# A change to a kernel

A Trainium2 kernel in Tile. Each change is traced through the code before it is run; then its result is given, and at the end why.

## The reference

~~~python
import math
import jax, jax.numpy as jnp
from jax import lax
import numpy as np
D_MODEL = 1024
BATCH = 1
SEQ = 2048
DEPTH = 1
MIX_WIDTH = D_MODEL
ATTN_WIDTH = MIX_WIDTH // 2
HEAD_DIM = 64
N_HEADS = ATTN_WIDTH // HEAD_DIM
SSM_WIDTH = MIX_WIDTH - ATTN_WIDTH
SSM_GROUP = 16
N_SSM_GROUPS = SSM_WIDTH // SSM_GROUP
STATE_DIM = 64
Q_BLOCK = 128
D_FF = ((8 * D_MODEL // 3 + 127) // 128) * 128
CONV_WIDTH = 3
IN_COLS = 3 * ATTN_WIDTH + N_HEADS + SSM_WIDTH
N_MOD = 6
EPS = 1e-6
NEG_INF = -1e30
kernel_name = "fox_s5_hymba_convffn_adaln"
def rmsnorm(x, g):
    x32 = x.astype(jnp.float32)
    y = x32 * lax.rsqrt(jnp.mean(x32 * x32, axis=-1, keepdims=True) + EPS)
    return (y * g.astype(jnp.float32)).astype(x.dtype)
def forgetting_attention(q, k, v, log_f):
    bsz, seq, nh, dh = q.shape
    nb = seq // Q_BLOCK
    cum = jnp.cumsum(log_f, axis=1).transpose(0, 2, 1)
    q_blocks = q.reshape(bsz, nb, Q_BLOCK, nh, dh).transpose(1, 0, 2, 3, 4)
    cum_blocks = cum.reshape(bsz, nh, nb, Q_BLOCK).transpose(2, 0, 1, 3)
    kpos = jnp.arange(seq)
    scale = dh ** -0.5
    def one_block(args):
        q_i, cum_i, i = args
        qpos = i * Q_BLOCK + jnp.arange(Q_BLOCK)
        s = jnp.einsum('bqhd,bkhd->bhqk', q_i, k,
                       preferred_element_type=jnp.float32) * scale
        s = s + cum_i[..., :, None] - cum[:, :, None, :]
        mask = kpos[None, :] <= qpos[:, None]
        s = jnp.where(mask, s, NEG_INF)
        p = jax.nn.softmax(s, axis=-1)
        return jnp.einsum('bhqk,bkhd->bqhd', p.astype(v.dtype), v)
    out = lax.map(one_block, (q_blocks, cum_blocks, jnp.arange(nb)))
    return out.transpose(1, 0, 2, 3, 4).reshape(bsz, seq, nh * dh)
def _scan_op(e1, e2):
    a1, b1 = e1
    a2, b2 = e2
    return a1 * a2, a2 * b1 + b2
def s5_ssm(u, a_re, a_im, log_dt, b_re, b_im, c_re, c_im, d_skip, w_glu, b_glu):
    bsz, seq, _ = u.shape
    f32 = jnp.float32
    ug = u.astype(f32).reshape(bsz, seq, N_SSM_GROUPS, SSM_GROUP)
    lam = lax.complex(a_re.astype(f32), a_im.astype(f32))
    dt = jnp.exp(log_dt.astype(f32))[:, None]
    lam_bar = jnp.exp(lam * dt)
    b_mat = lax.complex(b_re.astype(f32), b_im.astype(f32))
    b_bar = ((lam_bar - 1.0) / lam)[:, :, None] * b_mat
    bu = jnp.einsum('bsgc,gpc->bsgp', ug.astype(jnp.complex64), b_bar)
    a = jnp.broadcast_to(lam_bar, (1, seq) + lam_bar.shape)
    _, h = lax.associative_scan(_scan_op, (a, bu), axis=1)
    c_mat = lax.complex(c_re.astype(f32), c_im.astype(f32))
    y = jnp.real(jnp.einsum('bsgp,gcp->bsgc', h, c_mat)) + d_skip.astype(f32) * ug
    z = jax.nn.gelu(y)
    gate = jnp.einsum('bsgc,gcd->bsgd', z, w_glu.astype(f32)) + b_glu.astype(f32)
    out = z * jax.nn.sigmoid(gate)
    return out.reshape(bsz, seq, SSM_WIDTH).astype(u.dtype)
def causal_dwconv(h, w, b):
    ch = h.shape[-1]
    y = lax.conv_general_dilated(h, w.astype(h.dtype)[:, None, :], window_strides=(1,),
                                 padding=[(CONV_WIDTH - 1, 0)],
                                 dimension_numbers=('NWC', 'WIO', 'NWC'),
                                 feature_group_count=ch)
    return y + b.astype(h.dtype)
def setup_inputs(seed: int = 0) -> dict:
    key = jax.random.key(seed)
    ks = jax.random.split(key, 26)
    f32 = jnp.float32
    nrm = lambda k, shp, s: jax.random.normal(k, shp, f32) * s
    L, D, G, P, C = DEPTH, D_MODEL, N_SSM_GROUPS, STATE_DIM, SSM_GROUP
    a_im_base = math.pi * jnp.arange(P, dtype=f32)
    return {
        "x": nrm(ks[0], (BATCH, SEQ, D), 1.0),
        "c": nrm(ks[1], (BATCH, D), 1.0),
        "w_ada": nrm(ks[2], (L, D, N_MOD * D), 0.5 * D ** -0.5),
        "b_ada": nrm(ks[3], (L, N_MOD * D), 0.02),
        "g_mix": 1.0 + nrm(ks[4], (L, D), 0.02),
        "w_in": nrm(ks[5], (L, D, IN_COLS), D ** -0.5),
        "b_fgate": 3.0 + nrm(ks[6], (L, N_HEADS), 0.5),
        "a_re": -0.5 + nrm(ks[7], (L, G, P), 0.01),
        "a_im": a_im_base + nrm(ks[8], (L, G, P), 0.01),
        "log_dt": jax.random.uniform(ks[9], (L, G), f32, math.log(1e-3), math.log(1e-1)),
        "ssm_b_re": nrm(ks[10], (L, G, P, C), (2 * C) ** -0.5),
        "ssm_b_im": nrm(ks[11], (L, G, P, C), (2 * C) ** -0.5),
        "ssm_c_re": nrm(ks[12], (L, G, C, P), (2 * P) ** -0.5),
        "ssm_c_im": nrm(ks[13], (L, G, C, P), (2 * P) ** -0.5),
        "d_skip": nrm(ks[14], (L, G, C), 1.0),
        "w_glu": nrm(ks[15], (L, G, C, C), C ** -0.5),
        "b_glu": nrm(ks[16], (L, G, C), 0.02),
        "g_attn_out": 1.0 + nrm(ks[17], (L, ATTN_WIDTH), 0.02),
        "g_ssm_out": 1.0 + nrm(ks[18], (L, SSM_WIDTH), 0.02),
        "w_out": nrm(ks[19], (L, MIX_WIDTH, D), MIX_WIDTH ** -0.5),
        "g_ffn": 1.0 + nrm(ks[20], (L, D), 0.02),
        "w_up": nrm(ks[21], (L, D, 2 * D_FF), D ** -0.5),
        "conv_w": nrm(ks[22], (L, CONV_WIDTH, D_FF), CONV_WIDTH ** -0.5),
        "conv_b": nrm(ks[23], (L, D_FF), 0.02),
        "w_down": nrm(ks[24], (L, D_FF, D), D_FF ** -0.5),
        "g_final": 1.0 + nrm(ks[25], (D,), 0.02),
    }
def reference(x, c, w_ada, b_ada, g_mix, w_in, b_fgate, a_re, a_im, log_dt,
              ssm_b_re, ssm_b_im, ssm_c_re, ssm_c_im, d_skip, w_glu, b_glu,
              g_attn_out, g_ssm_out, w_out, g_ffn, w_up, conv_w, conv_b, w_down,
              g_final):
    bsz, seq, _ = x.shape
    silu_c = jax.nn.silu(c)
    for l in range(DEPTH):
        mod = (silu_c @ w_ada[l] + b_ada[l])[:, None, :]
        sh_m, sc_m, gt_m, sh_f, sc_f, gt_f = jnp.split(mod, N_MOD, axis=-1)
        h = rmsnorm(x, g_mix[l]) * (1.0 + sc_m) + sh_m
        proj = h @ w_in[l]
        q, k, v, f_logit, u = jnp.split(
            proj, [ATTN_WIDTH, 2 * ATTN_WIDTH, 3 * ATTN_WIDTH, 3 * ATTN_WIDTH + N_HEADS], axis=-1)
        q = q.reshape(bsz, seq, N_HEADS, HEAD_DIM)
        k = k.reshape(bsz, seq, N_HEADS, HEAD_DIM)
        v = v.reshape(bsz, seq, N_HEADS, HEAD_DIM)
        log_f = jax.nn.log_sigmoid(f_logit.astype(jnp.float32) + b_fgate[l].astype(jnp.float32))
        attn = rmsnorm(forgetting_attention(q, k, v, log_f), g_attn_out[l])
        ssm = rmsnorm(s5_ssm(u, a_re[l], a_im[l], log_dt[l], ssm_b_re[l], ssm_b_im[l],
                             ssm_c_re[l], ssm_c_im[l], d_skip[l], w_glu[l], b_glu[l]),
                      g_ssm_out[l])
        mix = jnp.concatenate([attn, ssm], axis=-1) @ w_out[l]
        x = x + gt_m * mix
        h = rmsnorm(x, g_ffn[l]) * (1.0 + sc_f) + sh_f
        gate_pre, val = jnp.split(h @ w_up[l], 2, axis=-1)
        gate_pre = causal_dwconv(gate_pre, conv_w[l], conv_b[l])
        y = (jax.nn.silu(gate_pre) * val) @ w_down[l]
        x = x + gt_f * y
    return rmsnorm(x, g_final)
_drawn_inputs = setup_inputs
def setup_inputs(seed=0):
    import zlib
    import numpy as np
    out = dict(_drawn_inputs(seed))
    spreads = {}
    factors = {'g_mix': 8.0,
     'a_re': 64.0,
     'a_im': 27.464,
     'log_dt': 34.68,
     'ssm_b_re': 37.496,
     'ssm_b_im': 41.488,
     'ssm_c_re': 35.288,
     'ssm_c_im': 40.336,
     'b_glu': 8.0,
     'g_attn_out': 25.982,
     'g_ssm_out': 24.509,
     'g_ffn': 8.0,
     'conv_b': 23.362,
     'g_final': 7.878}
    for name, (base, spread) in spreads.items():
        noise = np.random.default_rng([zlib.crc32(name.encode()), seed]).standard_normal(out[name].shape)
        drawn = base * np.exp(spread * noise) if base else spread * noise
        out[name] = __import__('jax').numpy.asarray(drawn.astype(out[name].dtype))
    for name, factor in factors.items():
        out[name] = (out[name] * factor).astype(out[name].dtype)
    return out
~~~

## The kernel

This version passes the check below. Parts that the changes do not touch are left out, as marked.

~~~python
import itertools
import math
from contextlib import ExitStack, contextmanager
import numpy as np
import concourse.bass as bass
import concourse.tile as tile
from concourse import mybir
from concourse.masks import make_identity
from concourse._compat import with_exitstack
F32 = mybir.dt.float32
F32R = mybir.dt.float32r
BF16 = mybir.dt.bfloat16
I32 = mybir.dt.int32
AF = mybir.ActivationFunctionType
ALU = mybir.AluOpType
AX = mybir.AxisListType
PSUM = bass.MemoryType.PSUM
DRAM = bass.MemoryType.DRAM
P = 128
# ... lines 20 to 22 left out
NB = 4
# ... lines 24 to 27 left out
DFF = 2816
NFF = DFF // P
EPS = 1e-6
NEG = -1e30
WSLOT = 1056
RSQRT_MAGIC = float(0x5F3759DF)
MAGIC = 12582912.0
FFG = (6, 6, 5, 5)
XB = 6
OPD = 2
RT = 1
ATB = 1
HOOK = 5
EACH = 1
LEAD = 4
NSC = 2
RING = 6
RINGL = 12
NHP = 9
ROOM = NHP + RING + RINGL
STEP = 3
FIRST = (0, 1)
LAST = (18, 19, 20, 21)
JOINT = ((1, 2), (3, 4, 5), (6, 7, 8))
KINDS = ("b11", "b21", "t1", "t2", "b22", "t3", "t4")
def _in_slots():
    out = []
    for cc, (c0, n) in enumerate(((1024, 256), (1280, 256), (1536, 264), (1800, 256))):
        for kh in range(2):
            out.append((c0, n, kh * 4, 4))
    return out
class Weights:
    def __init__(self, nc, pool, flat, dram):
        self.nc, self.pool, self.flat, self.dram = nc, pool, flat, dram
        self.kept = {}
    def raw(self, off, n, raw=None):
        if raw is None:
            raw = self.pool.tile([P, WSLOT], F32, name="w_raw", tag="w_raw", bufs=2)
        src = self.flat[off : off + P * n].rearrange("(p n) -> p n", p=P)
        self.last = self.nc.sync.dma_start(raw[:, :n], src)
        return raw
    def split(self, raw, n, hi=None, lo=None):
        nc = self.nc
        if hi is None:
            hi = self.pool.tile([P, 1024], F32R, name="w_hi", tag="w_hi", bufs=3)
            lo = self.pool.tile([P, 1024], F32R, name="w_lo", tag="w_lo", bufs=3)
        nc.scalar.copy(hi[:, :n], raw[:, :n])
        nc.vector.tensor_tensor(out=lo[:, :n], in0=raw[:, :n], in1=hi[:, :n].bitcast(F32), op=ALU.subtract)
        return hi, lo
    def split_parts(self, raws):
        hi = self.pool.tile([P, 1024], F32R, name="w_hi", tag="w_hi", bufs=3)
        lo = self.pool.tile([P, 1024], F32R, name="w_lo", tag="w_lo", bufs=3)
        for j, raw in enumerate(raws):
            self.split(raw, 512, hi[:, j * 512 : (j + 1) * 512], lo[:, j * 512 : (j + 1) * 512])
        return hi, lo
    def load(self, off, n, hi, lo):
        self.split(self.raw(off, n), n, hi, lo)
    def get(self, off, n):
        return self.split(self.raw(off, n), n)
    def get_kept(self, off, n):
        low = self.kept.get(off)
        if low is None:
            hi, lo = self.get(off, n)
            self.kept[off] = self.dram.tile([P, n], F32, name=f"wlo{off}")
            self.nc.sync.dma_start(self.kept[off], lo[:, :n].bitcast(F32))
            return hi, lo
        raw = self.raw(off, n)
        hi = self.pool.tile([P, 1024], F32R, name="w_hi", tag="w_hi", bufs=3)
        lo = self.pool.tile([P, 1024], F32R, name="w_lo", tag="w_lo", bufs=3)
        self.nc.sync.dma_start(lo[:, :n].bitcast(F32), low)
        self.nc.scalar.copy(hi[:, :n], raw[:, :n])
        return hi, lo
@with_exitstack
def hybrid_layer(ctx, tc, x, c_t, w_ada, b_col, gains, w_flat, bf_row, a_re, a_im, log_dt,
                 sb_re, sb_im, sc_re, sc_im, dskip, glu, bglu, conv, out):
    nc = tc.nc
    V, A, G, T, Q = nc.vector, nc.scalar, nc.gpsimd, nc.tensor, nc.sync
    const = ctx.enter_context(tc.tile_pool(name="const", bufs=1))
    wpool = ctx.enter_context(tc.tile_pool(name="w", bufs=2))
    small = ctx.enter_context(tc.tile_pool(name="small", bufs=4))
    dram = ctx.enter_context(tc.tile_pool(name="scratch", bufs=1, space=DRAM))
    mark = [None]
    @contextmanager
    def behind(ins=None):
        with tc.high_priority(), tc.issue_after((ins or mark[0]).ins):
            yield
    weights = Weights(nc, wpool, w_flat, dram)
    ident = const.tile([P, P], F32, name="ident")
    make_identity(nc, ident)
    identb = const.tile([P, P], BF16, name="identb")
    V.tensor_copy(identb, ident)
    ones = const.tile([P, 1], F32, name="ones")
    G.memset(ones, 1.0)
    sel = const.tile([P, 2], F32, name="sel")
# ... lines 122 to 137 stand in the diff
    Q.dma_start(bcol, b_col)
    ct = const.tile([P, 8], F32, name="ct")
    Q.dma_start(ct, c_t)
    mod = {k: const.tile([P, 8], F32, name=f"mod_{k}") for k in ("gm", "sm", "tm", "gf", "sf", "tf")}
    ss_att = const.tile([P, 4 * NB], F32, name="ss_att")
# ... lines 143 to 154 stand in the diff
            V.scalar_tensor_tensor(out=r, in0=t, scalar=1.5, in1=y, op0=ALU.add, op1=ALU.mult)
            y = r
        return y
    sil = const.tile([P, 8], F32, name="sil")
    A.activation(sil, ct, AF.Tanh, scale=0.5)
    V.tensor_scalar(out=sil, in0=sil, scalar1=1.0, scalar2=0.5, op0=ALU.add, op1=ALU.mult)
    V.tensor_tensor(out=sil, in0=sil, in1=ct, op=ALU.mult)
    def dt(name, shape):
        return dram.tile(shape, F32, name=name)
    qb_d = [dt(f"qb{b}", [H, 2, 64, TB]) for b in range(NB)]
    kb_d = [dt(f"kb{b}", [H, 2, 64, TB]) for b in range(NB)]
    cum_d = dt("cum", [2, H, S])
    v_d = [dt(f"v{b}", [4, P, H, 2, 64]) for b in range(NB)]
    u_d = dt("u_d", [S, 512])
    f_d = {b: dt(f"f{b}", [KT, P, TB]) for b in (2, 3)}
    att_d = [dt(f"att{b}", [4, P, TB]) for b in range(NB)]
    ssm_d = [dt(f"ssm{b}", [TB, 512]) for b in range(NB)]
    tab_d = [dt(f"tab{q}", [4, P, 1024]) for q in range(4)]
    tt_d = [dt(f"tt{q}", [8, P, P]) for q in range(4)]
    x1_d = {b: [dt(f"x1_{b}_{d}", [P, TB]) for d in range(8)] for b in (2, 3)}
    act_d = {i: dt(f"act{i}", [2, P, 2, TB]) for i in FIRST + LAST}
    op_d = {j: {k: dt(f"op{j}{k}", [P, 2, TB]) for k in KINDS} for js in JOINT for j in js}
    off = 0
    vfu_slots, qk_slots, out_slots, up_slots, dn_slots = [], [], [], [], []
    for _, n, _, kn in _in_slots():
        vfu_slots.append((off, n * kn, n)); off += P * n * kn
    for _ in range(8):
        qk_slots.append((off, 1024)); off += P * 1024
    for _ in range(8):
        out_slots.append((off, 1024)); off += P * 1024
    for _ in range(2 * NFF):
        up_slots.append((off, 1024)); off += P * 1024
    for g in FFG:
        gs = []
        for _ in range(8):
            gs.append((off, g * P)); off += P * P * g
        dn_slots.append(gs)
    def opened(stack, name, **kw):
        return stack.enter_context(tc.tile_pool(name=name, reuse_waits="tile", **kw))
    hp_ctx, vq_ctx = ExitStack(), ExitStack()
    hp = opened(hp_ctx, "h", bufs=9)
    vq = opened(vq_ctx, "vq", bufs=2, side="right")
    vqp_ctx = ExitStack()
    vq_psum = opened(vqp_ctx, "vq_ps", bufs=1, space=PSUM, side="right")
    in_ctx = ExitStack()
    qs_psum = in_ctx.enter_context(tc.tile_pool(name="qs_ps", bufs=1, space=PSUM))
    in_ps = in_ctx.enter_context(tc.tile_pool(name="in_ps", bufs=1, space=PSUM))
    xp = in_ctx.enter_context(tc.tile_pool(name="x", bufs=3))
    st = in_ctx.enter_context(tc.tile_pool(name="stage", bufs=2))
    def proj_ps():
        return in_ps.tile([P, 512], F32, name="proj_ps", tag="proj", bufs=4)
    def misc_ps():
        return in_ps.tile([P, 512], F32, name="misc_ps", tag="misc", bufs=1)
    def prep_ps():
        return in_ps.tile([P, 512], F32, name="prep_ps", tag="prep", bufs=1)
    def vq_ps():
        return vq_psum.tile([P, 512], F32, name="vq_ps", tag="vq", bufs=1)
    def pair_ps(pool):
        n = itertools.count()
        return lambda: vq_ps() if next(n) % 2 else pool.tile([P, 512], F32, name="qs_ps", tag="qs", bufs=1)
    sc_extra = []
    def max_ps():
        return am_ps()
    am_n = itertools.count()
    def am_ps():
        n = next(am_n) % 4 if sc_extra else 0
        if n >= 2:
            return sc_extra[n - 2]()
        return att_ps.tile([P, 512], F32, name="sc_ps", tag="sc", bufs=2)
    def vq_a(name, shape, dtype):
        return vq.tile(shape, dtype, name=name, tag="vq_a")
    def vq_b(name, shape, dtype):
        return vq.tile(shape, dtype, name=name, tag="vq_b")
    def vq_c(name, shape, dtype):
        return vq.tile(shape, dtype, name=name, tag="vq_c")
    def ada_first():
        ps_fns = (vq_ps, lambda: qs_psum.tile([P, TB], F32, name="ada_ps", tag="qs", bufs=1))
        for hf in range(2):
            cols, js = slice(hf * TB, (hf + 1) * TB), slice(hf * 4, hf * 4 + 4)
            acc = ap_.tile([P, D], F32, name="ada_acc", tag="ada_acc", bufs=2)[:, 0:TB]
# ... lines 235 to 264 left out
    def ada_col(acc, ps_fn, sec, dst, j0=0, n=8):
        ps = ps_fn()
        for j in range(n):
            T.matmul(ps[:, j : j + 1], lhsT=acc[:, j * P : (j + 1) * P], rhs=ones[:, 0:1], start=True, stop=True)
        c0 = sec * 8 + j0
        V.tensor_tensor(out=dst, in0=ps[:, 0:n], in1=bcol[:, c0 : c0 + n], op=ALU.add)
    def fold_gain(dst, g0):
        V.scalar_tensor_tensor(out=dst, in0=dst, scalar=1.0, in1=gain[:, g0 : g0 + 8], op0=ALU.add, op1=ALU.mult)
# ... lines 273 to 286 left out
    def over_channels(ps, r, n):
        for i in range(n):
            T.transpose(ps[:, i * P : (i + 1) * P], r[:, i : i + 1].broadcast_to([P, P]), ident)
    def norm_sums(acc, ps_fn):
        ps = ps_fn()
# ... lines 292 to 294 left out
        ps = ps_fn()
# ... lines 296 to 299 left out
        ps = ps_fn()
# ... lines 301 to 317 left out
    def h_f():
        return small.tile([P, TB], F32, name="h_f", tag="h_f", bufs=2)
    def modulate(rows, rt, scale, shift, keep=None):
        res = []
        for k in range(KT):
            f = h_f()
            V.scalar_tensor_tensor(out=f, in0=rows[k // 2][:, k % 2], scalar=scale[:, k : k + 1], in1=rt,
# ... lines 325 to 346 left out
    def token_rows(pss, h, s0, sl, n):
        for k in range(KT):
            hi, lo = h[k]
            wh, wl = sl[k // 4]
            c0 = (k % 4) * n
            for i, ps in enumerate(pss):
                ts = slice((s0 + i) * P, (s0 + i + 1) * P)
                lh, ll = hi[:, ts], lo[:, ts]
                for j, (lt, rt) in enumerate(((lh, wh), (lh, wl), (ll, wh))):
                    mark[0] = T.matmul(ps[:, 0:n], lhsT=lt, rhs=rt[:, c0 : c0 + n], start=(k == 0 and j == 0),
                             stop=(k == KT - 1 and j == 2))
    def proj_u(b, rows, wu):
        h = modulate(*rows, mod["gm"], mod["sm"], f_d.get(b))
        for cc in (2, 3):
# ... lines 361 to 365 left out
            for s, ps in enumerate(pss):
# ... lines 367 to 369 left out
                c0 = 8 if cc == 2 else 0
# ... lines 371 to 373 left out
                A.copy(ust, ps[:, c0 : c0 + 256])
# ... lines 375 to 377 left out
    def proj_qkv(b, h, vq_ps, hook=None, each=iter(())):
        def qk(ms):
# ... lines 380 to 387 left out
            for m, ps in zip(ms, pss):
                hi = vq_a("qk_hi", [P, TB], F32R)
                lo = vq_b("qk_lo", [P, TB], F32R)
                sc = 0.125 if m < 4 else 1.0
                A.activation(hi, ps, AF.Copy, scale=sc)
                V.scalar_tensor_tensor(out=lo, in0=ps, scalar=sc, in1=hi.bitcast(F32), op0=ALU.mult,
# ... lines 394 to 418 left out
    def exp_acc(pool, src, shape, tag, tl=None):
# ... lines 420 to 423 left out
        ei = tl("ei", I32)
        V.tensor_scalar(out=xx, in0=src, scalar1=88.0, scalar2=-170.0, op0=ALU.min, op1=ALU.max)
        V.tensor_scalar(out=n, in0=xx, scalar1=LOG2E, scalar2=MAGIC, op0=ALU.mult, op1=ALU.add)
        V.tensor_scalar(out=n, in0=n, scalar1=MAGIC, scalar2=None, op0=ALU.subtract)
        V.scalar_tensor_tensor(out=r, in0=n, scalar=-LN2_HI, in1=xx, op0=ALU.mult, op1=ALU.add)
        V.scalar_tensor_tensor(out=r, in0=n, scalar=-LN2_LO, in1=r, op0=ALU.mult, op1=ALU.add)
        cs = [1.0 / 5040, 1.0 / 720, 1.0 / 120, 1.0 / 24, 1.0 / 6, 0.5, 1.0]
        V.tensor_scalar(out=p, in0=r, scalar1=cs[0], scalar2=cs[1], op0=ALU.mult, op1=ALU.add)
        for cf in cs[2:]:
            V.tensor_tensor(out=p, in0=p, in1=r, op=ALU.mult)
            V.tensor_scalar(out=p, in0=p, scalar1=cf, scalar2=None, op0=ALU.add)
        V.tensor_tensor(out=p, in0=p, in1=r, op=ALU.mult)
        V.tensor_scalar(out=p, in0=p, scalar1=1.0, scalar2=None, op0=ALU.add)
        V.tensor_scalar(out=e, in0=n, scalar1=0.5, scalar2=MAGIC, op0=ALU.mult, op1=ALU.add)
        V.tensor_scalar(out=e, in0=e, scalar1=MAGIC, scalar2=None, op0=ALU.subtract)
        V.tensor_tensor(out=n, in0=n, in1=e, op=ALU.subtract)
# ... lines 440 to 445 left out
    bf = const.tile([P, H], F32, name="bf")
    Q.dma_start(bf, bf_row)
    f_all = st.tile([P, 16, H], F32, name="f_all", bufs=1)
    def forget():
# ... lines 450 to 455 left out
        G.memset(off_m, 1.0)
        ov = off_m.rearrange("p (h t) -> p h t", h=H)
        G.affine_select(out=ov, in_=ov, pattern=[[-16, H], [0, 16]], compare_op=ALU.is_ge, fill=0.0, base=0,
                        channel_multiplier=1)
        G.affine_select(out=off_m, in_=off_m, pattern=[[1, P]], compare_op=ALU.is_ge, fill=0.0, base=-1,
                        channel_multiplier=-1)
        z, az, q, s2, y = tl("z"), tl("az"), tl("q"), tl("s2"), tl("y")
        V.tensor_tensor(out=z.rearrange("p (h t) -> p t h", h=H), in0=f_all,
                        in1=bf.unsqueeze(1).broadcast_to([P, 16, H]), op=ALU.add)
        V.scalar_tensor_tensor(out=az, in0=z, scalar=-1.0, in1=z, op0=ALU.mult, op1=ALU.min)
        e = exp_acc(None, az, shp, "fx", tl)
        V.tensor_scalar(out=q, in0=e, scalar1=2.0, scalar2=None, op0=ALU.add)
        V.reciprocal(out=q, in_=q)
        V.tensor_tensor(out=q, in0=q, in1=e, op=ALU.mult)
        V.tensor_tensor(out=s2, in0=q, in1=q, op=ALU.mult)
        V.tensor_scalar(out=y, in0=s2, scalar1=1.0 / 17, scalar2=1.0 / 15, op0=ALU.mult, op1=ALU.add)
# ... lines 472 to 474 left out
        V.scalar_tensor_tensor(out=y, in0=y, scalar=-2.0, in1=q, op0=ALU.mult, op1=ALU.mult)
        V.scalar_tensor_tensor(out=y, in0=z, scalar=0.0, in1=y, op0=ALU.min, op1=ALU.add)
        ps = misc_ps()
        T.transpose(ps[:, 0:P], y, ident)
        lf, cum = az, tl("cum")
        V.tensor_copy(lf, ps[:, 0:P])
        V.tensor_tensor_scan(out=cum, data0=ones.broadcast_to([P, P]), data1=lf, initial=0.0, op0=ALU.mult, op1=ALU.add)
        ps2 = misc_ps()
        T.matmul(ps2[:, 0:1], lhsT=off_m, rhs=cum[:, P - 1 : P], start=True, stop=True)
        offs = small.tile([P, 8], F32, name="offs", tag="rs_v")[:, 0:1]
        V.tensor_copy(offs, ps2[:, 0:1])
        V.tensor_scalar(out=cum, in0=cum, scalar1=offs, scalar2=-1.0, op0=ALU.add, op1=ALU.mult)
        chi, clo = tl("hi", F32R), tl("lo", F32R)
        V.tensor_copy(chi, cum)
        V.tensor_tensor(out=clo, in0=cum, in1=chi.bitcast(F32), op=ALU.subtract)
# ... lines 490 to 495 left out
        V.tensor_scalar(out=n, in0=w, scalar1=2.0 / math.pi, scalar2=MAGIC, op0=ALU.mult, op1=ALU.add)
        V.tensor_scalar(out=n, in0=n, scalar1=MAGIC, scalar2=None, op0=ALU.subtract)
# ... lines 498 to 505 left out
        V.tensor_scalar(out=r, in0=r, scalar1=0.8, scalar2=-0.8, op0=ALU.min, op1=ALU.max)
        V.tensor_tensor(out=r2, in0=r, in1=r, op=ALU.mult)
        V.tensor_scalar(out=sp, in0=r2, scalar1=1.0 / 362880, scalar2=-1.0 / 5040, op0=ALU.mult, op1=ALU.add)
# ... lines 509 to 511 left out
        V.tensor_tensor(out=sp, in0=sp, in1=r, op=ALU.mult)
        V.tensor_scalar(out=cp, in0=r2, scalar1=-1.0 / 3628800, scalar2=1.0 / 40320, op0=ALU.mult, op1=ALU.add)
# ... lines 514 to 516 left out
        V.tensor_scalar(out=q, in0=n, scalar1=0.25, scalar2=MAGIC, op0=ALU.mult, op1=ALU.add)
        V.tensor_scalar(out=q, in0=q, scalar1=MAGIC, scalar2=-4.0, op0=ALU.subtract, op1=ALU.mult)
        V.tensor_tensor(out=q, in0=q, in1=n, op=ALU.add)
        V.tensor_scalar(out=q, in0=q, scalar1=2.0, scalar2=-2.0, op0=ALU.min, op1=ALU.max)
        V.scalar_tensor_tensor(out=t, in0=q, scalar=-1.0, in1=q, op0=ALU.mult, op1=ALU.max)
        V.tensor_scalar(out=n, in0=t, scalar1=-1.0, scalar2=2.0, op0=ALU.mult, op1=ALU.add)
        V.tensor_tensor(out=q, in0=q, in1=n, op=ALU.mult)
        V.tensor_scalar(out=t, in0=t, scalar1=-1.0, scalar2=1.0, op0=ALU.mult, op1=ALU.add)
        V.tensor_tensor(out=sn, in0=q, in1=cp, op=ALU.mult)
        V.tensor_tensor(out=n, in0=t, in1=sp, op=ALU.mult)
        V.tensor_tensor(out=sn, in0=sn, in1=n, op=ALU.add)
        V.tensor_tensor(out=cn, in0=t, in1=cp, op=ALU.mult)
        V.tensor_tensor(out=n, in0=q, in1=sp, op=ALU.mult)
        V.tensor_tensor(out=cn, in0=cn, in1=n, op=ALU.subtract)
    r8 = const.tile([P, NPAIR], F32, name="r8")
    hb = const.tile([P, NG], F32, name="hb")
# ... lines 533 to 539 left out
    def ssm_tables(pp):
# ... lines 541 to 549 left out
        V.tensor_scalar(out=hb, in0=hb, scalar1=0.5, scalar2=None, op0=ALU.mult)
# ... lines 551 to 560 left out
        V.tensor_tensor(out=zr, in0=ar, in1=dtt, op=ALU.mult)
        V.tensor_tensor(out=zi, in0=ai, in1=dtt, op=ALU.mult)
# ... lines 563 to 569 left out
        V.tensor_tensor(out=lr[:, 1, :], in0=e1, in1=wc, op=ALU.mult)
        V.tensor_tensor(out=li[:, 1, :], in0=e1, in1=ws, op=ALU.mult)
# ... lines 572 to 576 left out
        V.tensor_tensor(out=r8, in0=e1, in1=e1, op=ALU.mult)
        V.tensor_tensor(out=r8, in0=r8, in1=r8, op=ALU.mult)
        V.tensor_tensor(out=r8, in0=r8, in1=r8, op=ALU.mult)
        nr, den, fr, fi = tl("nr"), tl("den"), tl("fr"), tl("fi")
        V.tensor_scalar(out=nr, in0=lr[:, 1, :], scalar1=1.0, scalar2=None, op0=ALU.subtract)
        ni = li[:, 1, :]
        V.tensor_tensor(out=den, in0=ar, in1=ar, op=ALU.mult)
        V.tensor_tensor(out=t4, in0=ai, in1=ai, op=ALU.mult)
        V.tensor_tensor(out=den, in0=den, in1=t4, op=ALU.add)
        V.reciprocal(out=den, in_=den)
        V.tensor_tensor(out=fr, in0=nr, in1=ar, op=ALU.mult)
        V.tensor_tensor(out=t4, in0=ni, in1=ai, op=ALU.mult)
        V.tensor_tensor(out=fr, in0=fr, in1=t4, op=ALU.add)
        V.tensor_tensor(out=fr, in0=fr, in1=den, op=ALU.mult)
        V.tensor_tensor(out=fi, in0=ni, in1=ar, op=ALU.mult)
        V.tensor_tensor(out=t4, in0=nr, in1=ai, op=ALU.mult)
        V.tensor_tensor(out=fi, in0=fi, in1=t4, op=ALU.subtract)
# ... lines 594 to 620 left out
        for i0, tr_, ti_ in ((3, pl_re, pl_im), (7, ph_re, ph_im)):
            G.memset(tr_[:, :, 0:1], 1.0)
            G.memset(ti_[:, :, 0:1], 0.0)
# ... lines 624 to 628 left out
        def batches(marks):
            kz = tl("kz", [16, 4, 16, 16])
            G.memset(kz[:, :, 0:8, :], 0.0)
            kt = kz[:, :, 8:16, :]
            for q in range(4):
                with tc.issue_after(marks[q].ins):
# ... lines 635 to 647 left out
                    for r0 in range(0, 4, 2):
# ... lines 649 to 654 left out
                        G.dma_start(td[:, r0 : r0 + 2, 256:512], c_t_.rearrange("p q a b -> p q (a b)"))
                        G.dma_start(td[:, r0 : r0 + 2, 512:768], s_t_.rearrange("p q a b -> p q (a b)"))
                    for half in range(2):
# ... lines 658 to 666 left out
                        V.tensor_tensor(out=dg, in0=ident[0:16, 0:16].unsqueeze(1).broadcast_to([16, 4, 16]),
# ... lines 668 to 672 left out
                    for pr in range(4):
                        wb = tl("wb", [P, 2 * P])
                        ps = misc_ps()
                        for a, e in enumerate((e_re, e_im)):
                            T.transpose(ps[:, a * P : (a + 1) * P], e[:, pr].rearrange("p j c -> p (j c)"), ident)
                        A.copy(wb, ps[:, 0 : 2 * P])
                        Q.dma_start(td[:, pr, 0:256], wb)
                    for a, f in enumerate((f_re, f_im)):
                        c0 = 768 + a * P
                        Q.dma_start(td[:, :, c0 : c0 + P], f[:, :, 1:9, :].rearrange("p q m c -> p q (m c)"))
        return batches
    def ssm(sp, sps):
        fts = [sp.tile([P, 2, 2, P], F32, name=f"ft{i}", bufs=1) for i in range(2)]
        for ft in fts:
            G.memset(ft, 0.0)
        def stage_a(p, vin):
# ... lines 689 to 699 left out
            cs, sn = tab[:, 256:512], tab[:, 512:768]
            csb = cs.unsqueeze(1).broadcast_to([P, 2, 256])
            snb = sn.unsqueeze(1).broadcast_to([P, 2, 256])
            ps = sps.tile([P, 512], F32, name="in_ps", tag="in", bufs=1)
            c0 = (p % 4) * 32
            for kb in range(2):
                uc = sp.tile([P, 2, 8, 16], F32, name="uc", tag="uc")
                A.copy(uc, vin[kb][:, :, c0 : c0 + 32].rearrange("k j (g c) -> k g j c", g=2))
                for g in range(2):
                    T.transpose(ps[:, g * 256 + kb * P : g * 256 + (kb + 1) * P],
                                uc[:, g].rearrange("k j c -> k (j c)"), ident)
# ... lines 711 to 728 left out
            hs = sp.tile([P, 2, 257], F32, name="hs", tag="hs")
            V.tensor_tensor(out=hs[:, :, 1:257], in0=gg, in1=csb, op=ALU.mult)
            V.tensor_tensor(out=m2, in0=gg, in1=snb, op=ALU.mult)
            V.memset(hs[:, :, 0:1], 0.0)
            V.tensor_tensor(out=hs[:, 0, 1:257], in0=hs[:, 0, 1:257], in1=m2[:, 1], op=ALU.subtract)
            V.tensor_tensor(out=hs[:, 1, 1:257], in0=hs[:, 1, 1:257], in1=m2[:, 0], op=ALU.add)
            return ft, ttg, glt, ug, hs
        def stage_b(p, vout, ft, ttg, glt, ug, hs):
            yp = sps.tile([P, 512], F32, name="y_ps", tag="y", bufs=1)
            for g in range(2):
                yo = yp[:, g * 256 : (g + 1) * 256]
                T.matmul(yo, lhsT=ttg[:, g, :], rhs=ug[:, g, :], start=True, stop=False)
                T.matmul(yo, lhsT=ft[:, 0, g], rhs=hs[:, 0, 0:256], start=False, stop=False)
                T.matmul(yo, lhsT=ft[:, 1, g], rhs=hs[:, 1, 0:256], start=False, stop=True)
            y2 = sp.tile([P, 512], F32, name="y2", tag="y2", bufs=1)
            A.activation(y2, yp, AF.Square, scale=math.sqrt(0.044715))
            V.scalar_tensor_tensor(out=y2, in0=y2, scalar=1.0, in1=yp, op0=ALU.add, op1=ALU.mult)
            A.activation(y2, y2, AF.Tanh, scale=math.sqrt(2.0 / math.pi))
            z = sp.tile([P, 512], F32, name="z", tag="z")
            V.scalar_tensor_tensor(out=z, in0=y2, scalar=1.0, in1=yp, op0=ALU.add, op1=ALU.mult)
            gp = sps.tile([P, 512], F32, name="g_ps", tag="out", bufs=1)
            th = sp.tile([P, 512], F32, name="th", tag="th")
            for g in range(2):
                T.matmul(gp[:, g * 256 : (g + 1) * 256], lhsT=glt[:, g, :], rhs=z[:, g * 256 : (g + 1) * 256],
                         start=True, stop=True)
            for g in range(2):
                A.activation(th[:, g * 256 : (g + 1) * 256], gp[:, g * 256 : (g + 1) * 256], AF.Tanh, scale=0.25,
                             bias=hb[:, 2 * p + g : 2 * p + g + 1])
            o4 = th
            V.scalar_tensor_tensor(out=o4, in0=th, scalar=1.0, in1=z, op0=ALU.add, op1=ALU.mult)
            c0 = (p % 4) * 32
            pt = sps.tile([P, 512], F32, name="tr_ps", tag="out", bufs=1)
            for kb in range(2):
                for g in range(2):
                    T.transpose(pt[:, (2 * kb + g) * P : (2 * kb + g + 1) * P],
                                o4[:, g * 256 + kb * P : g * 256 + (kb + 1) * P], ident)
            for kb in range(2):
                A.activation(vout[kb][:, :, c0 : c0 + 32].rearrange("k t (g c) -> k g t c", g=2),
                             pt[:, kb * 256 : (kb + 1) * 256].rearrange("k (g t c) -> k g t c", g=2, t=8), AF.Copy, scale=0.25)
        vin = vout = None
        pend = None
        for p in range(NPAIR + 1):
            nxt = None
            if p < NPAIR:
                if p % 4 == 0:
                    vin = []
                    for kb in range(2):
                        t = sp.tile([P, 8, P], F32, name="vin", tag=f"vin{kb}")
                        src = u_d[kb * 1024 : (kb + 1) * 1024, (p // 4) * P : (p // 4 + 1) * P]
                        Q.dma_start(t, src.rearrange("(k j) c -> k j c", j=8))
                        vin.append(t)
                nxt = stage_a(p, vin)
            if pend is not None:
                pp_ = p - 1
                if pp_ % 4 == 0:
                    vout = [sp.tile([P, 8, P], F32, name="vout", tag=f"vout{kb}", bufs=1) for kb in range(2)]
                stage_b(pp_, vout, *pend)
                if pp_ % 4 == 3:
                    cols = slice((pp_ // 4) * P, (pp_ // 4 + 1) * P)
                    for kb in range(2):
                        for hf in range(2):
                            dst = ssm_d[kb * 2 + hf][:, cols].rearrange("(k j) c -> k j c", j=8)
                            Q.dma_start(dst, vout[kb][hf * 64 : (hf + 1) * 64])
            pend = nxt
    def att_max(b, h):
        nch = b + 1
        qa = next(qa_t)
        qb = att_pool.tile([P, TB], F32R, name="qb", tag="qb")
        Q.dma_start(qa[0:64, :].bitcast(F32), qb_d[b][h, 1])
        Q.dma_start(qb.bitcast(F32), qb_d[b][h].rearrange("a d t -> (a d) t"))
        ka = {}
        mx = small.tile([P, 4, NB], F32, name="mx", tag="mx")
        steps = []
        def load(ch):
            t = next(ka_t[-1])
            Q.dma_start(t[0:64, :].bitcast(F32), kb_d[ch][h, 0])
            Q.dma_start(t[64:66, :].bitcast(F32), cum_d[:, h, ch * TB : (ch + 1) * TB])
            ka[ch] = t
        def part(ch, s):
            if s == 0:
# ... lines 809 to 820 stand in the diff
            pt = max_ps()
            T.transpose(pt[0:4, 0:P], mneg, ident)
            rrow = small.tile([4, P], F32R, name="rrow", tag="rrow", bufs=2)
            V.tensor_copy(rrow, pt[0:4, 0:P])
            Q.dma_start(qa[66:67, :].rearrange("o (s n) -> o s n", n=P).bitcast(F32), rrow.bitcast(F32))
        for ch in [b] + list(range(b)):
            for s in range(4):
                steps.append(lambda ch=ch, s=s: part(ch, s))
        last = steps.pop()
        steps.append(lambda: (last(), finish_max()))
        return steps, (qa, qb, ka)
    at_tile, sq_tile = {}, {}
    def att_main(b, h, qa, qb, ka):
        o_ps = att_ps.tile([P, 512], F32, name="o_ps", tag="o", bufs=1)
        acc = [att_pool.tile([P, TB], F32, name=f"acc{j}", tag=f"acc{j}", bufs=1) for j in range(2 if b else 1)]
        state = {"first": True, "held": None, "kb": None, "vt": None, "acc": [False, False]}
        def part(ch, i):
            if i == 0:
                kbt = att_pool.tile([P, TB], F32R, name="kb", tag="kb")
                Q.dma_start(kbt.bitcast(F32), kb_d[ch][h].rearrange("a d t -> (a d) t"))
                vt = att_pool.tile([P, 4, P], F32R, name="vv", tag="vv")
                Q.dma_start(vt.rearrange("p t (a d) -> p t a d", a=2).bitcast(F32),
                            v_d[ch][:, :, h].rearrange("t p a d -> p t a d"))
                state["kb"], state["vt"] = kbt, vt
            kbt, vt = state["kb"], state["vt"]
            c0 = min(i * P, 256) if ch == b else 0
            cs = slice(c0, 512)
            ks = slice(i * P, (i + 1) * P)
            ps = am_ps()
# ... lines 850 to 863 stand in the diff
            j = 1 if (i == 3 and ch != b) else 0
            eng = V
            if not state["acc"][j]:
                eng.tensor_copy(acc[j], pf)
                state["acc"][j] = True
            else:
                eng.tensor_tensor(out=acc[j][:, cs], in0=acc[j][:, cs], in1=pf[:, cs], op=ALU.add)
            T.matmul(o_ps[:, cs], lhsT=vt[:, i, :], rhs=ph[:, cs], start=first, stop=False)
            if b == 0 and i == 0:
                state["held"] = (vt, pl)
            else:
                T.matmul(o_ps[:, cs], lhsT=vt[:, i, :], rhs=pl[:, cs], start=False,
                         stop=(b > 0 and ch == b - 1 and i == 3))
            state["first"] = False
        def fin():
            held = state["held"]
            if held is not None:
                T.matmul(o_ps, lhsT=held[0][:, 0, :], rhs=held[1], start=False, stop=True)
            g = h % 2
            if g == 0:
                at_tile[0] = (att_pool.tile([P, TB], F32, name="at", tag="at", bufs=ATB),
                              att_pool.tile([P, TB], F32, name="sums", tag="sums", bufs=1))
            at, sums = at_tile[0]
            mine, other = slice(g * 64, (g + 1) * 64), slice((1 - g) * 64, (2 - g) * 64)
            A.copy(at[mine], o_ps[other])
            V.tensor_tensor(out=at[mine], in0=o_ps[mine], in1=at[mine], op=ALU.add)
            if b > 0:
                V.tensor_tensor(out=acc[0], in0=acc[0], in1=acc[1], op=ALU.add)
            A.copy(sums[mine], acc[0][other])
            V.tensor_tensor(out=sums[mine], in0=sums[mine], in1=acc[0][mine], op=ALU.add)
            if g == 0:
                return
            pt = max_ps()
            for s in range(4):
                T.matmul(pt[:, 2 * s : 2 * s + 2], lhsT=sums[:, s * P : (s + 1) * P], rhs=sel, start=True, stop=True)
            rd = small.tile([P, 8], F32, name="rd", tag="rd")
            V.reciprocal(out=rd, in_=pt[:, 0:8])
            rx = sums
            A.copy(rx.rearrange("p (a n) -> p a n", n=64), rd.unsqueeze(2).broadcast_to([P, 8, 64]))
            rp = max_ps()
            for s in range(4):
                T.transpose(rp[:, s * P : (s + 1) * P], rx[:, s * P : (s + 1) * P], ident)
            V.tensor_tensor(out=at, in0=at, in1=rp, op=ALU.mult)
            Q.dma_start(att_d[b][h // 2], at)
            if h == 1:
                pool, tag = (att_pool, "acc1") if b == 0 else (sq_pool[-1], "sq_att")
                sq_tile[0] = pool.tile([P, TB], F32, name="sq_att", tag=tag, bufs=1)
            sum_squares(sq_tile[0], h == 1, at, slice(0, TB), V, rx)
            if h == H - 1:
                ps = max_ps()
                token_sums(ps, sq_tile[0], 0, 4)
                V.tensor_copy(ss_att[:, 4 * b : 4 * b + 4], ps[:, 0:4])
        steps = []
        for ch in [b] + list(range(b)):
            for i in range(4):
                steps.append(lambda ch=ch, i=i: part(ch, i))
        steps.append(fin)
        return steps
    def attention(blocks, lead=0):
        heads = [(b, h) for b in blocks for h in range(H)]
        steps, cur = att_max(*heads[0])
        for f in steps:
            f()
        for j, (b, h) in enumerate(heads):
            nsteps, nxt = att_max(*heads[j + 1]) if j + 1 < len(heads) else ([], None)
            msteps, done = att_main(b, h, *cur), 0
            for n, f in enumerate(msteps):
                f()
                todo = min(len(nsteps), -(-len(nsteps) * (n + 1) // max(1, len(msteps) - lead)))
                while done < todo:
                    nsteps[done]()
                    done += 1
            cur = nxt
    late_acc = []
    def ada_late(sec, key):
        late_acc.append((ada_acc(sec, V), sec, key))
    def ada_cols():
        with tc.issue_after(mark[0].ins):
            while late_acc:
                acc, sec, key = late_acc.pop(0)
                ada_col(acc, prep_ps, sec, mod[key])
    def ada_mid(pool, sec, key):
        for hf in range(2):
            acc = pool.tile([P, TB], F32, name="ada_mid", tag="ka2", bufs=1)
            for k in range(KT):
                wt = att_pool.tile([P, TB], F32, name="wada", tag=f"ka{3 + k % 2}", bufs=1)
                Q.dma_start(wt, w_ada[sec, k, :, hf * TB : (hf + 1) * TB])
                sc = sil[:, k : k + 1]
                if k == 0:
                    V.tensor_scalar(out=acc, in0=wt, scalar1=sc, scalar2=None, op0=ALU.mult)
                else:
                    V.scalar_tensor_tensor(out=acc, in0=wt, scalar=sc, in1=acc, op0=ALU.mult, op1=ALU.add)
# ... lines 956 to 959 left out
    with tc.tile_pool(name="prep", bufs=1) as pp, tc.tile_pool(name="wu", bufs=1) as wup:
# ... lines 961 to 983 left out
    def aug_tiles(pool, nm, n, i0=0):
        ts = [pool.tile([67, TB], F32R, name=f"{nm}{i}", tag=f"{nm}{i}", bufs=1) for i in range(i0, i0 + n)]
        for t in ts:
            G.memset(t[64:67, :].bitcast(F32), 1.0)
        return ts
    qa_t, ka_all = itertools.cycle(aug_tiles(att_pool, "qa", 2)), aug_tiles(att_pool, "ka", 2)
# ... lines 990 to 1006 left out
    def mix_t(b, tag="row", late_parts=None, ps_fn=None):
# ... lines 1008 to 1016 left out
        rows, ss = [], small.tile([P, 8], F32, name="ss")
        for s in range(4):
# ... lines 1019 to 1022 left out
            A.activation(junk, t[:, 1], AF.Square, accum_out=ss[:, s : s + 1])
# ... lines 1024 to 1029 left out
        for k in range(4):
            ps = ps_fn()
            for s in range(4):
                T.transpose(ps[:, s * P : (s + 1) * P], rows[s][:, 1, k * P : (k + 1) * P], ident)
            f = scratch()
            A.activation(f, ps, AF.Copy, scale=gain[:, 20 + k : 21 + k])
# ... lines 1036 to 1070 left out
    def up(h2, i):
# ... lines 1072 to 1088 left out
        A.activation(t, gs[:, 0:TB], AF.Identity, scale=cv[:, i, 0:1], bias=cv[:, i, 3:4])
        V.scalar_tensor_tensor(out=t, in0=gs[:, 1 : TB + 1], scalar=cv[:, i, 1:2], in1=t, op0=ALU.mult, op1=ALU.add)
        V.scalar_tensor_tensor(out=t, in0=gs[:, 2 : TB + 2], scalar=cv[:, i, 2:3], in1=t, op0=ALU.mult, op1=ALU.add)
        A.activation(gs[:, 0:TB], t, AF.Tanh, scale=0.5)
# ... lines 1093 to 1158 left out
    def up_pair(i, ops, ups):
# ... lines 1160 to 1171 left out
        E = V if i < 4 else G
# ... lines 1173 to 1182 left out
        def product(ps, w, c0, op, first=True):
            n = 0
            for k in range(4):
                hi, lo = ops[op][k]
                a, b = (t[:, c0 + k * P : c0 + (k + 1) * P] for t in w)
# ... lines 1188 to 1190 left out
        X, Z = bank("x", 2), bank("z", 1)
        product(X, (g_hi, g_lo), 0, "b11")
        Y = bank("y", 2)
# ... lines 1194 to 1201 left out
        A.copy(ga, X)
        V.tensor_tensor(out=ga, in0=Y, in1=ga, op=ALU.add)
        A.copy(vb, Z)
        product(X, (s12_hi, s12_lo), HW, "t2", False)
        A.copy(gb, X)
# ... lines 1207 to 1210 left out
        product(X, (s43_hi, s43_lo), HW, "t3", False)
        A.copy(va, X)
        V.tensor_tensor(out=vb, in0=X, in1=vb, op=ALU.add)
# ... lines 1214 to 1218 left out
        A.activation(t, gs[:, 0:n], AF.Identity, scale=cv[:, i, 0:1], bias=cv[:, i, 3:4])
        V.scalar_tensor_tensor(out=t, in0=gs[:, 1 : n + 1], scalar=cv[:, i, 1:2], in1=t, op0=ALU.mult, op1=ALU.add)
        V.scalar_tensor_tensor(out=t, in0=gs[:, 2 : n + 2], scalar=cv[:, i, 2:3], in1=t, op0=ALU.mult, op1=ALU.add)
        A.activation(gs[:, 0:n], t, AF.Tanh, scale=0.5)
# ... lines 1223 to 1238 left out
        def comb(a, b, to):
            V.tensor_tensor(out=to, in0=a, in1=b, op=ALU.subtract)
            return to
# ... lines 1242 to 1254 left out
    def down_both(ap, rp, dps, misc):
# ... lines 1256 to 1259 left out
        def w_cols(f0, n, d):
            raw = wpool.tile([P, WSLOT], F32, name="w_raw", tag="w_raw", bufs=2)
            o, c0 = 0, 0
            for g, m in enumerate(FFG):
                lo, hi = max(f0, c0), min(f0 + n, c0 + m)
                if lo < hi:
# ... lines 1266 to 1268 left out
                    weights.last = Q.dma_start(raw[:, o : o + k], view[:, (lo - c0) * P : (hi - c0) * P])
                    o += k
                c0 += m
# ... lines 1272 to 1275 left out
        def fill():
# ... lines 1277 to 1292 left out
        def done(n):
            state["live"] -= n
            fill()
# ... lines 1296 to 1306 left out
        fill()
        y = {2: [], 3: []}
        def add(b, d, ps, ts=slice(0, TB), base=None):
# ... lines 1310 to 1322 left out
        for d in range(8):
            w = weights.split(w_cols(0, n, d), n * P)
            for b in (2, 3):
# ... lines 1326 to 1329 left out
                A.activation(t, ps, AF.Copy, scale=tf[:, d : d + 1])
            state["room"] = min(state["room"] + STEP, 4 + 7 * len(JOINT[0]))
            with tc.issue_after(weights.last.ins):
                fill()
# ... lines 1334 to 1339 left out
        for g, js in enumerate(JOINT):
# ... lines 1341 to 1351 left out
            for dp in range(4):
# ... lines 1353 to 1376 left out
                if dp < 3:
                    fetch(js, dp + 1)
                    state["room"] = min(state["room"] + 4, ROOM)
                    with tc.issue_after(weights.last.ins):
                        fill()
                elif g + 1 < len(JOINT):
                    fetch(JOINT[g + 1], 0)
                def product(ps, w, c0, step, kind, start=True):
                    for j in range(n):
                        ah, al = ops[kind][j]
                        a, bb = (t[:, c0 + j * step : c0 + j * step + P] for t in w)
# ... lines 1388 to 1393 left out
                X, Y, Z = bank("x"), bank("y"), bank("z")
                product(X, wa, 0, 2 * P, "b11")
                product(Y, wa, P, 2 * P, "b21")
                add(2, d1, X)
# ... lines 1398 to 1400 left out
                product(X, w12, n * P, P, "t2", False)
                add(3, d1, X)
                product(Z, w43, 0, P, "b22", False)
                add(3, d1, Z)
                product(X, w43, n * P, P, "t3", False)
                add(2, d2, X)
                add(3, d2, X)
# ... lines 1408 to 1457 left out
    def finish_last(b, yt, sq, p, ps_fn):
# ... lines 1459 to 1466 left out
        for d in (1, 0, 2, 3, 4, 5, 6, 7):
            o = yt[d][:, ts]
            if d in ((0, 2, 4, 6) if p == 0 else (1, 3, 6)):
                A.activation(o, o, AF.Copy, scale=gain[:, 24 + d : 25 + d])
                G.tensor_tensor(out=o, in0=o, in1=rb, op=ALU.mult)
# ... lines 1472 to 1475 left out
    with tc.tile_pool(name="ssm", bufs=2) as sp, tc.tile_pool(name="ssm_ps", bufs=1, space=PSUM) as sps:
# ... lines 1477 to 1479 left out
    cv = const.tile([P, NFF, 4], F32, name="cv")
    Q.dma_start(cv, conv)
    carry = const.tile([P, NFF, 2], F32, name="carry")
    G.memset(carry, 0.0)
# ... lines 1484 to 1498 left out
    ka_t.append(itertools.cycle(ka_all + aug_tiles(att_pool, "ka", 3, 2) + aug_tiles(fp, "kx", 1)))
# ... lines 1500 to 1606 left out
def _layout(inp):
# ... lines 1608 to 1614 left out
    a["gains"] = np.concatenate([f["g_mix"][0].reshape(8, P).T, f["g_ffn"][0].reshape(8, P).T,
                                 mixg.reshape(8, P).T, f["g_final"].reshape(8, P).T], axis=1)
# ... lines 1617 to 1620 left out
    for c0, n, k0, kn in _in_slots():
        add(w_in[k0 * P : (k0 + kn) * P, c0 : c0 + n].reshape(kn, P, n).transpose(1, 0, 2))
# ... lines 1623 to 1626 left out
    for i in range(NFF):
        for br in range(2):
            c0 = br * DFF + i * P
            add(w_up[:, c0 : c0 + P].reshape(KT, P, P).transpose(1, 0, 2))
# ... lines 1631 to 1654 left out
    a["conv"] = np.concatenate([f["conv_w"][0], f["conv_b"]], axis=0).reshape(4, NFF, P).transpose(2, 1, 0)
# ... lines 1656 to 1674 left out
~~~

## The check

Each version is built for the chip and then run in the instruction-level simulator with its race detector on. The run must end, and the outputs must be finite and agree with the reference within bounds. A version can fail by a data race, a semaphore race, a deadlock, NaN or inf, wrong values, a read of memory that it has not written, or a refusal by the build. The simulator fills memory that was never written with NaN and refuses most reads of bytes that still belong to an earlier tile. Tile gives a tile its slot at its first write; tiles of one tag take their slots in the order in which the code first writes them, while other ready work may be reordered; a deadlock over slots is found when the kernel is built. The race detector takes semaphore waits and drains, with what follows from them, as order. Queue order serves between TensorE's matmuls and transposes, except in the row-tile case below; on another engine it does not order a compute instruction's write after an earlier compute instruction's read, whatever the distance. It also counts as data races, when nothing orders them, two engines on one PSUM bank and 32-partition quadrant, reads included; two matmuls from different row tiles of one tiling mode into one bank and quadrant; and two Pool instructions in which different Q7 cores both read or both write the same 16 partitions, the cores being counted from each operand's start partition. A wait on an engine's compute instruction covers its earlier compute instructions. Most reads of SBUF or PSUM bytes last written under another tensor's name are refused, padding included.

## Change 1, to the kernel above

~~~diff
--- before.py
+++ after.py
@@ -122,16 +122,14 @@
     G.memset(sel, 0.0)
     for g in range(2):
         G.memset(sel[g * 64 : (g + 1) * 64, g : g + 1], 1.0)
-    mask_t = const.tile([P, 2 * P], BF16, name="mask_t")
+    mask_t = const.tile([P, P], BF16, name="mask_t")
     G.memset(mask_t, 0.0)
-    G.affine_select(out=mask_t[:, P : 2 * P], in_=mask_t[:, P : 2 * P], pattern=[[1, P]],
-                    compare_op=ALU.is_ge, fill=NEG, base=0, channel_multiplier=-1)
-    G.memset(mask_t[:, 0:P], NEG)
-    mask_q = const.tile([P, 2 * P], BF16, name="mask_q")
+    G.affine_select(out=mask_t, in_=mask_t, pattern=[[1, P]], compare_op=ALU.is_ge, fill=NEG, base=0,
+                    channel_multiplier=-1)
+    mask_q = const.tile([P, 4 * P], BF16, name="mask_q")
     G.memset(mask_q, 0.0)
-    G.affine_select(out=mask_q[:, 0:P], in_=mask_q[:, 0:P], pattern=[[-1, P]],
+    G.affine_select(out=mask_q[:, 3 * P :], in_=mask_q[:, 3 * P :], pattern=[[-1, P]],
                     compare_op=ALU.is_ge, fill=NEG, base=0, channel_multiplier=1)
-    G.memset(mask_q[:, P : 2 * P], NEG)
     gain = const.tile([P, 32], F32, name="gain")
     Q.dma_start(gain, gains)
     bcol = const.tile([P, 48], F32, name="bcol")
@@ -143,12 +141,12 @@
     def rsqrt_mean(ss, n, width):
         v = small.tile([P, 8], F32, name="rs_v")[:, :n]
         V.tensor_scalar(out=v, in0=ss, scalar1=1.0 / width, scalar2=EPS, op0=ALU.mult, op1=ALU.add)
-        i = small.tile([P, 8], I32, name="rs_i")[:, :n]
+        i = small.tile([P, 8], I32, name="rs_i", bufs=2)[:, :n]
         V.tensor_scalar(out=i, in0=v.bitcast(I32), scalar1=1, scalar2=None, op0=ALU.logical_shift_right)
         V.tensor_scalar(out=i, in0=i, scalar1=-1.0, scalar2=RSQRT_MAGIC, op0=ALU.mult, op1=ALU.add)
         y = i.bitcast(F32)
         for _ in range(3):
-            t = small.tile([P, 8], F32, name="rs_t")[:, :n]
+            t = small.tile([P, 8], F32, name="rs_t", bufs=2)[:, :n]
             r = small.tile([P, 8], F32, name="rs_y")[:, :n]
             V.tensor_tensor(out=t, in0=y, in1=y, op=ALU.mult)
             V.scalar_tensor_tensor(out=t, in0=t, scalar=-0.5, in1=v, op0=ALU.mult, op1=ALU.mult)
@@ -809,12 +807,14 @@
                 load(ch)
             n = max(256, (s + 1) * P) if ch == b else 512
             ps = max_ps()
-            T.matmul(ps[:, 0:n], lhsT=qa[0:66, s * P : (s + 1) * P], rhs=ka[ch][0:66, 0:n], start=True,
-                     stop=(ch != b))
+            T.matmul(ps[:, 0:n], lhsT=qa[0:66, s * P : (s + 1) * P], rhs=ka[ch][0:66, 0:n], start=True, stop=True)
+            to = mx[:, s, ch : ch + 1]
             if ch == b:
-                m0, mn = s * P, (2 * P if s == 0 else P)
-                T.matmul(ps[:, m0 : m0 + mn], lhsT=identb, rhs=mask_q[:, 0:mn], start=False, stop=True)
-            V.reduce_max(out=mx[:, s, ch : ch + 1], in_=ps[:, 0:n], axis=AX.X)
+                sc = ps[:, 0 : (s + 1) * P]
+                V.tensor_tensor_reduce(out=sc, in0=sc, in1=mask_q[:, (3 - s) * P :], scale=1.0, scalar=3.0 * NEG,
+                                       op0=ALU.add, op1=ALU.max, accum_out=to)
+            else:
+                V.reduce_max(out=to, in_=ps[:, 0:n], axis=AX.X)
         def finish_max():
             mneg = small.tile([P, 4], F32, name="mneg", tag="mneg")
             V.reduce_max(out=mneg, in_=mx[:, :, 0:nch], axis=AX.X, negate=True)
@@ -850,14 +850,14 @@
             T.matmul(ps[:, cs], lhsT=kbt[:, ks], rhs=qb[:, cs], start=True, stop=False)
             T.matmul(ps[:, cs], lhsT=ka[ch][:, ks], rhs=qa[:, cs], start=False, stop=(ch != b))
             if ch == b:
-                if i == 3:
-                    T.matmul(ps[:, 256:512], lhsT=identb, rhs=mask_t, start=False, stop=True)
-                else:
-                    T.matmul(ps[:, c0 : c0 + P], lhsT=identb, rhs=mask_t[:, P : 2 * P], start=False, stop=True)
+                T.matmul(ps[:, i * P : (i + 1) * P], lhsT=identb, rhs=mask_t, start=False, stop=True)
             pf = att_pool.tile([P, TB], F32, name="pf", tag="pf", bufs=2)
             ph = att_pool.tile([P, TB], F32R, name="ph", tag="ph")
             pl = att_pool.tile([P, TB], F32R, name="pl", tag="pl", bufs=3)
-            A.activation(pf[:, cs], ps[:, cs], AF.Exp)
+            e0 = i * P if ch == b else 0
+            if e0 > c0:
+                G.memset(pf[:, c0:e0], 0.0)
+            A.activation(pf[:, e0:], ps[:, e0:], AF.Exp)
             A.copy(ph[:, cs], pf[:, cs])
             V.tensor_tensor(out=pl[:, cs], in0=pf[:, cs], in1=ph[:, cs].bitcast(F32), op=ALU.subtract)
             first = state["first"]
~~~

### Trace

1. Inventory in diff order.
   - Hunk 1: `mask_t` shrinks to [128,128] BF16 and `mask_q` grows to [128,512] BF16. Two Pool memsets of NEG disappear.
   - Hunk 2: tags `rs_i` and `rs_t` go from 4 slots to 2.
   - Hunk 3: in `att_max`, the diagonal mask matmul becomes a VectorE `tensor_tensor_reduce` over a PSUM tile, writing it in place and `mx[:, s, ch]`.
   - Hunk 4: in `att_main`, the mask matmul is one 128-column block. `pf` gets a Pool memset for `c0:e0`, and `AF.Exp` starts at `e0`.

2. Contents of `mask_t`. After the memset to 0, `affine_select` with `pattern=[[1, P]]` and multiplier -1 keeps column j where j - p >= 0 and fills NEG elsewhere. Partitions are keys and columns queries, so a query before its key is masked. This is the same triangle the old `mask_t[:, P : 2 * P]` held.

3. Contents of `mask_q`. Columns 0..383 stay 0. In 384..511, p - j >= 0 is kept. The reader takes `mask_q[:, (3 - s) * P :]`:
   - s=0: columns 384..511, width 128, all triangle.
   - s=1: columns 256..511, width 256, 128 zeros then triangle.
   - s=3: columns 0..511, 384 zeros then triangle.
   The widths equal `sc = ps[:, 0 : (s + 1) * P]` each time. Every byte is covered by the memset under the same name. Both Pool instructions start at partition 0, so each Q7 core keeps its own partitions.

4. Space. Masks went from 512+512 to 256+1024 bytes per partition, +256. Four [P,8] 4-byte slots go away, at 32 bytes each, -128. Net growth is 128 bytes. The total cannot be formed because the pools are partly left out.

5. Can two slots starve `rsqrt_mean`? Per call there is one `rs_i`, last read as `y` in the first trip of the loop (the `t` square and the `r` product). Each trip takes one `rs_t`, dead after `r` is written. Trip 3 needs the slot of trip 1, whose last reader is the `r` of trip 1, which trip 3 already depends on through `y`. No tile of either tag is returned; the result is `rs_y`, unchanged. A later call waits only on earlier VectorE work, so there is no cycle.

6. The score bank in `att_max`. For ch == b, s=0, n = max(256,128) = 256: the matmul fills columns 0..255 with start and stop, and VectorE touches 0..127. For s=3, n=512 and all 512 are touched. No unwritten column is read. For ch != b, `reduce_max` stays over 512 columns. With the identity matmul removed, VectorE now depends directly on the score matmul.

7. Is the new instruction legal? Its inputs are one fp32 PSUM tensor and one bf16 SBUF tensor. The Trainium skill's PSUM page allows a VectorE instruction one tensor input from PSUM and requires 4-byte dtypes for its PSUM writes; `sc` is fp32. Output and `in0` are the same addresses exactly, with no shifted overlap. Only one tensor input is in SBUF, so the two-quadrant hang condition does not arise. The accumulator target is fp32 SBUF, so no low-precision accumulation. The Trainium skill does not describe `tensor_tensor_reduce` by name; the call supplies scale, initial value and both ops explicitly.

8. Values. With scale 1.0 and add, an allowed key gives s + 0, a forbidden one about -1e30. The max starts at -3e30, finite in fp32, and the diagonal key is always allowed, so the initial value never wins. Earlier, the PE added the same 0 or NEG. `mx[:, s, ch]` is then read by `V.reduce_max(out=mneg, ...)`. Same-engine reading needs a semaphore, and Tile draws it from the recorded output. Columns 0..b of `mx` are all written for every s.

9. Does the in-place PSUM write harm a later user of the `sc` slot? VectorE leaves has_written bits alone, and every next user begins with `start=True` or a transpose. The slot passes on only after the VectorE instruction, so the bank has no simultaneous PE access.

10. `att_main`, diagonal chunk, trips by hand:
    - i=0: c0=0, e0=0; mask on 0..127; exp 0..511.
    - i=1: c0=128, e0=128; mask on 128..255; exp 128..511.
    - i=2: c0=256, e0=256; mask 256..383; exp 256..511.
    - i=3: c0=256, e0=384; mask 384..511; memset of `pf` 256..383; exp 384..511.
    For i=3, queries 256..383 all precede keys 384..511, so zero is the right probability. The unmasked scores there are never exponentiated, hence no overflow. Off the diagonal e0=0 and nothing changes.

11. Group flags at i=3: no stop names columns 256..383 of `ps`. They are also never read. At i=0 the passing form already reads columns 128..511 after a stop that named only 0..127. On the chip `last_mm` has no effect.

12. Are all readers of `pf` covered? `A.copy(ph[:, cs], pf[:, cs])`, the subtract and the `acc` add at i=3 read 256..511: 128 from the memset, 128 from exp. The full-width `eng.tensor_copy(acc[j], pf)` happens at ch == b, i=0 for j=0, and at the first off-diagonal i=3 for j=1. Both have c0=0, so neither sees the memset form.

13. The delicate access: `pf` has two slots, and at i=3 its first write comes from Pool while ScalarE writes other bytes of the same slot. Suppose the old holder is the i=1 tile, still read by the VectorE subtract and add. Does exp also wait for those readers? Disjoint columns give exp no write-after-write edge to the memset. The slot was handed over on a release that, by Tile's model, depends on all accessors of the old tile. Tile generates all semaphores, so a tile written in parts by two engines is within its charge. If only the first writer waited, exp could race; nothing printed shows that restriction.

14. Could the early memset cause a deadlock? It needs no input, so it may claim the second `pf` slot early, but only after the i=2 tile was first written. The i=3 tile then waits for its scores, and the `sc` banks ahead of it are freed by earlier exps, which already own their `pf`, and by maxima, which need none. No later `pf` is needed first. Pool's own queue sees a wait on VectorE and ScalarE readers of an earlier `pf`, which do not need later Pool work in the printed lines.

15. Weighing. Shapes, masks, initial value and coverage close. The riskiest new access is the Pool-then-ScalarE fill of `pf`, closed by Tile's release over all accessors; after it come the builder's treatment of `tensor_tensor_reduce` and the 128-byte growth. No certain failure was found, so the forecast is that the version passes.

Verdict before the run: it passes the check (chance of passing: 80 in 100).

### Result

The version passed the check. It also gave the right result on a Trainium2 chip.

## Why change 1 passed

A near version produced NaN or inf:

~~~text
NonfiniteError: dt.float32@sc_ps_5081_set:[[512, 128], [1, 512]]_acted has 799 nonfinite elements, 1.21917724609375%
~~~

From that version to this one (the hunks that bear on the fault; 2 others are left out):

~~~diff
--- before.py
+++ after.py
@@ -115,4 +115,6 @@
     ident = const.tile([P, P], F32, name="ident")
     make_identity(nc, ident)
+    identb = const.tile([P, P], BF16, name="identb")
+    V.tensor_copy(identb, ident)
     ones = const.tile([P, 1], F32, name="ones")
     G.memset(ones, 1.0)
@@ -121,7 +123,11 @@
     for g in range(2):
         G.memset(sel[g * 64 : (g + 1) * 64, g : g + 1], 1.0)
-    mask = const.tile([P, 4 * P], BF16, name="mask")
-    G.memset(mask, 0.0)
-    G.affine_select(out=mask[:, 3 * P :], in_=mask[:, 3 * P :], pattern=[[-1, P]],
+    mask_t = const.tile([P, P], BF16, name="mask_t")
+    G.memset(mask_t, 0.0)
+    G.affine_select(out=mask_t, in_=mask_t, pattern=[[1, P]], compare_op=ALU.is_ge, fill=NEG, base=0,
+                    channel_multiplier=-1)
+    mask_q = const.tile([P, 4 * P], BF16, name="mask_q")
+    G.memset(mask_q, 0.0)
+    G.affine_select(out=mask_q[:, 3 * P :], in_=mask_q[:, 3 * P :], pattern=[[-1, P]],
                     compare_op=ALU.is_ge, fill=NEG, base=0, channel_multiplier=1)
     gain = const.tile([P, 32], F32, name="gain")
@@ -843,13 +849,14 @@
             ps = am_ps()
             T.matmul(ps[:, cs], lhsT=kbt[:, ks], rhs=qb[:, cs], start=True, stop=False)
-            T.matmul(ps[:, cs], lhsT=ka[ch][:, ks], rhs=qa[:, cs], start=False, stop=True)
+            T.matmul(ps[:, cs], lhsT=ka[ch][:, ks], rhs=qa[:, cs], start=False, stop=(ch != b))
+            if ch == b:
+                T.matmul(ps[:, i * P : (i + 1) * P], lhsT=identb, rhs=mask_t, start=False, stop=True)
             pf = att_pool.tile([P, TB], F32, name="pf", tag="pf", bufs=2)
             ph = att_pool.tile([P, TB], F32R, name="ph", tag="ph")
             pl = att_pool.tile([P, TB], F32R, name="pl", tag="pl", bufs=3)
-            A.activation(pf[:, cs], ps[:, cs], AF.Exp)
-            if ch == b:
-                m = pf[:, c0 : (i + 1) * P]
-                G.affine_select(out=m, in_=m, pattern=[[1, (i + 1) * P - c0]], compare_op=ALU.is_ge, fill=0.0,
-                                base=c0 - i * P, channel_multiplier=-1)
+            e0 = i * P if ch == b else 0
+            if e0 > c0:
+                G.memset(pf[:, c0:e0], 0.0)
+            A.activation(pf[:, e0:], ps[:, e0:], AF.Exp)
             A.copy(ph[:, cs], pf[:, cs])
             V.tensor_tensor(out=pl[:, cs], in0=pf[:, cs], in1=ph[:, cs].bitcast(F32), op=ALU.subtract)
~~~

The easiest break was overflow in `AF.Exp`. Row maxima cover allowed keys only, so a future key's score may lie far above the maximum.

Two lines prevent it. `T.matmul(ps[:, i * P : (i + 1) * P], lhsT=identb, rhs=mask_t, start=False, stop=True)` adds about -1e30 to future keys before the exponential. At i=3, `A.activation(pf[:, e0:], ps[:, e0:], AF.Exp)` starts at 384, and `G.memset(pf[:, c0:e0], 0.0)` supplies zeros for 256..383.

The near version builds the triangle of `mask_q` under the name `mask`; its row maximum is not printed. It exponentiated `ps[:, cs]` unmasked, and `G.affine_select` zeroed `pf` only afterwards. Its message names an activated `sc_ps` view, 128 by 512, with 799 nonfinite elements (799/65536 = 1.219 %). It does not name the instruction. Likely it is the diagonal i=0 exponential: there c0 = 0 gives width 512, and the first 128-column block holds 8128 strictly future pairs. Off-diagonal keys are all allowed, so the row maximum covers them, and their exponential is the same in the version that passed.

The deciding rule comes from the code and the message: the simulator rejects a nonfinite activation result even if a later instruction would overwrite it.

The trace in hindsight. Step 10 decided it: "never exponentiated, hence no overflow", with the triangle of step 2 masked before the exponential. Steps 13 and 14 lean on Tile's release rule and on Pool work partly left out, and step 9's "every next user" includes the unprinted `token_sums`. The pass settles, for this build and simulator, the acceptance of `tensor_tensor_reduce` in place on PSUM, the extra 128 bytes, and the two-engine fill of `pf`. The separate run on the chip also gave right values.

To carry over. When a causal mask moves around an exponential whose row maximum covers allowed entries only, check trip by trip that every exponentiated column is masked beforehand or skipped, and that skipped columns are filled before full-range readers.
